# Initial credits and shifted thresholds for the reuse semaphores of the projection, attention and mixing phases

A Trainium2 kernel in raw Bass, reviewed for correctness before it was run.

## The reference

~~~python
import jax, jax.numpy as jnp
from jax import lax
import numpy as np
D_MODEL = 1024
BATCH = 1
SEQ = 2048
DEPTH = 1
N_HEADS = 8
QK_NOPE_DIM = 64
QK_ROPE_DIM = 32
QK_DIM = QK_NOPE_DIM + QK_ROPE_DIM
V_HEAD_DIM = 64
Q_LORA_RANK = 384
KV_LORA_RANK = 256
ROPE_THETA = 10000.0
Q_BLOCK = 128
CONV_CHANNELS = 512
CONV_WIDTH = 31
FFN_HIDDEN = -(-8 * D_MODEL // (3 * 256)) * 256
N_MOD = 6
EPS = 1e-6
NEG_INF = -1e30
IN_WIDTHS = (Q_LORA_RANK, KV_LORA_RANK, QK_ROPE_DIM, 2 * CONV_CHANNELS, D_MODEL, D_MODEL)
SPLIT_IDX = (Q_LORA_RANK,
             Q_LORA_RANK + KV_LORA_RANK,
             Q_LORA_RANK + KV_LORA_RANK + QK_ROPE_DIM,
             Q_LORA_RANK + KV_LORA_RANK + QK_ROPE_DIM + 2 * CONV_CHANNELS,
             Q_LORA_RANK + KV_LORA_RANK + QK_ROPE_DIM + 2 * CONV_CHANNELS + D_MODEL)
IN_WIDTH = sum(IN_WIDTHS)
kernel_name = "hybrid_mla_conformer_adaln_block"
def rms_norm(x, gain):
    xf = x.astype(jnp.float32)
    y = xf * lax.rsqrt(jnp.mean(xf * xf, axis=-1, keepdims=True) + EPS)
    return (y * gain.astype(jnp.float32)).astype(x.dtype)
def layer_norm(x, gain, bias):
    xf = x.astype(jnp.float32)
    mu = jnp.mean(xf, axis=-1, keepdims=True)
    xc = xf - mu
    y = xc * lax.rsqrt(jnp.mean(xc * xc, axis=-1, keepdims=True) + EPS)
    return (y * gain.astype(jnp.float32) + bias.astype(jnp.float32)).astype(x.dtype)
def rope_tables(positions, dtype):
    inv_freq = ROPE_THETA ** (-jnp.arange(0, QK_ROPE_DIM, 2, dtype=jnp.float32) / QK_ROPE_DIM)
    ang = positions.astype(jnp.float32)[..., None] * inv_freq
    return jnp.cos(ang).astype(dtype), jnp.sin(ang).astype(dtype)
def apply_rope(t, cos, sin):
    t1, t2 = jnp.split(t, 2, axis=-1)
    return jnp.concatenate([t1 * cos - t2 * sin, t2 * cos + t1 * sin], axis=-1)
def mla_attention(q_nope, q_rope, k_nope, k_rope, v):
    seq = q_nope.shape[1]
    scale = QK_DIM ** -0.5
    outs = []
    for i in range(seq // Q_BLOCK):
        s0, s1 = i * Q_BLOCK, (i + 1) * Q_BLOCK
        logits = (jnp.einsum('bqhd,bkhd->bhqk', q_nope[:, s0:s1], k_nope[:, :s1])
                  + jnp.einsum('bqhr,bkr->bhqk', q_rope[:, s0:s1], k_rope[:, :s1]))
        logits = logits.astype(jnp.float32) * scale
        causal = (s0 + jnp.arange(Q_BLOCK))[:, None] >= jnp.arange(s1)[None, :]
        probs = jax.nn.softmax(jnp.where(causal, logits, NEG_INF), axis=-1).astype(v.dtype)
        outs.append(jnp.einsum('bhqk,bkhd->bqhd', probs, v[:, :s1]))
    return jnp.concatenate(outs, axis=1)
def causal_depthwise_conv(u, w, b):
    rhs = w.astype(u.dtype)[:, None, :]
    y = lax.conv_general_dilated(u, rhs, window_strides=(1,), padding=[(CONV_WIDTH - 1, 0)],
                                 dimension_numbers=('NWC', 'WIO', 'NWC'),
                                 feature_group_count=u.shape[-1])
    return y + b
def hybrid_layer(x, c_act, cos, sin, w_ada, b_ada, g_mix, w_in, g_q, w_uq, g_kv, w_ukv, w_o_attn,
                 w_dw, b_dw, g_cn, b_cn, w_pw2, w_out, g_ffn, w_gu, w_down):
    bsz, seq, _ = x.shape
    mod = (c_act @ w_ada + b_ada)[:, None, :]
    sh1, sc1, gt1, sh2, sc2, gt2 = jnp.split(mod, N_MOD, axis=-1)
    h = rms_norm(x, g_mix) * (1 + sc1) + sh1
    proj = h @ w_in
    q_lat, kv_lat, k_rope, glu_in, gate_a, gate_b = jnp.split(proj, SPLIT_IDX, axis=-1)
    q = (rms_norm(q_lat, g_q) @ w_uq).reshape(bsz, seq, N_HEADS, QK_DIM)
    q_nope = q[..., :QK_NOPE_DIM]
    q_rope = apply_rope(q[..., QK_NOPE_DIM:], cos[:, :, None, :], sin[:, :, None, :])
    k_rope = apply_rope(k_rope, cos, sin)
    kv = (rms_norm(kv_lat, g_kv) @ w_ukv).reshape(bsz, seq, N_HEADS, QK_NOPE_DIM + V_HEAD_DIM)
    k_nope, v = kv[..., :QK_NOPE_DIM], kv[..., QK_NOPE_DIM:]
    attn = mla_attention(q_nope, q_rope, k_nope, k_rope, v).reshape(bsz, seq, N_HEADS * V_HEAD_DIM)
    y_attn = attn @ w_o_attn
    glu_a, glu_b = jnp.split(glu_in, 2, axis=-1)
    u = causal_depthwise_conv(glu_a * jax.nn.sigmoid(glu_b), w_dw, b_dw)
    y_conv = jax.nn.silu(layer_norm(u, g_cn, b_cn)) @ w_pw2
    y = jax.nn.sigmoid(gate_a) * y_attn + jax.nn.sigmoid(gate_b) * y_conv
    x = x + gt1 * (y @ w_out)
    h = rms_norm(x, g_ffn) * (1 + sc2) + sh2
    g, up = jnp.split(h @ w_gu, 2, axis=-1)
    x = x + gt2 * ((jax.nn.silu(g) * up) @ w_down)
    return x
def setup_inputs(seed: int = 0) -> dict:
    key = jax.random.key(seed)
    ks = jax.random.split(key, 24)
    f32 = jnp.float32
    L, D = DEPTH, D_MODEL
    def w(k, shape, fan_in, mult=1.0):
        return jax.random.normal(k, shape, f32) * (mult * fan_in ** -0.5)
    def gain(k, shape):
        return 1.0 + 0.02 * jax.random.normal(k, shape, f32)
    def bias(k, shape):
        return 0.01 * jax.random.normal(k, shape, f32)
    x = jax.random.normal(ks[0], (BATCH, SEQ, D), f32)
    c = jax.random.normal(ks[1], (BATCH, D), f32)
    offset = jax.random.randint(ks[2], (BATCH, 1), 0, 1024, dtype=jnp.int32)
    positions = offset + jnp.arange(SEQ, dtype=jnp.int32)[None, :]
    return {
        "x": x,
        "c": c,
        "positions": positions,
        "w_ada": w(ks[3], (L, D, N_MOD * D), D, 0.5),
        "b_ada": bias(ks[4], (L, N_MOD * D)),
        "g_mix": gain(ks[5], (L, D)),
        "w_in": w(ks[6], (L, D, IN_WIDTH), D),
        "g_q": gain(ks[7], (L, Q_LORA_RANK)),
        "w_uq": w(ks[8], (L, Q_LORA_RANK, N_HEADS * QK_DIM), Q_LORA_RANK),
        "g_kv": gain(ks[9], (L, KV_LORA_RANK)),
        "w_ukv": w(ks[10], (L, KV_LORA_RANK, N_HEADS * (QK_NOPE_DIM + V_HEAD_DIM)), KV_LORA_RANK),
        "w_o_attn": w(ks[11], (L, N_HEADS * V_HEAD_DIM, D), N_HEADS * V_HEAD_DIM),
        "w_dw": w(ks[12], (L, CONV_WIDTH, CONV_CHANNELS), CONV_WIDTH),
        "b_dw": bias(ks[13], (L, CONV_CHANNELS)),
        "g_cn": gain(ks[14], (L, CONV_CHANNELS)),
        "b_cn": bias(ks[15], (L, CONV_CHANNELS)),
        "w_pw2": w(ks[16], (L, CONV_CHANNELS, D), CONV_CHANNELS),
        "w_out": w(ks[17], (L, D, D), D),
        "g_ffn": gain(ks[18], (L, D)),
        "w_gu": w(ks[19], (L, D, 2 * FFN_HIDDEN), D),
        "w_down": w(ks[20], (L, FFN_HIDDEN, D), FFN_HIDDEN),
        "g_final": gain(ks[21], (D,)),
    }
def reference(x, c, positions, w_ada, b_ada, g_mix, w_in, g_q, w_uq, g_kv, w_ukv, w_o_attn,
              w_dw, b_dw, g_cn, b_cn, w_pw2, w_out, g_ffn, w_gu, w_down, g_final):
    cos, sin = rope_tables(positions, x.dtype)
    c_act = jax.nn.silu(c)
    for l in range(DEPTH):
        x = hybrid_layer(x, c_act, cos, sin, w_ada[l], b_ada[l], g_mix[l], w_in[l], g_q[l], w_uq[l],
                         g_kv[l], w_ukv[l], w_o_attn[l], w_dw[l], b_dw[l], g_cn[l], b_cn[l],
                         w_pw2[l], w_out[l], g_ffn[l], w_gu[l], w_down[l])
    return rms_norm(x, g_final)
_drawn_inputs = setup_inputs
def setup_inputs(seed=0):
    import zlib
    import numpy as np
    out = dict(_drawn_inputs(seed))
    spreads = {}
    factors = {'b_ada': 6.121,
     'g_mix': 8.0,
     'g_q': 8.0,
     'w_uq': 3.972,
     'g_kv': 8.0,
     'b_dw': 42.768,
     'g_cn': 32.76,
     'b_cn': 60.264,
     'g_ffn': 8.0,
     'g_final': 7.35}
    for name, (base, spread) in spreads.items():
        noise = np.random.default_rng([zlib.crc32(name.encode()), seed]).standard_normal(out[name].shape)
        drawn = base * np.exp(spread * noise) if base else spread * noise
        out[name] = __import__('jax').numpy.asarray(drawn.astype(out[name].dtype))
    for name, factor in factors.items():
        out[name] = (out[name] * factor).astype(out[name].dtype)
    return out
~~~

## The kernel before

This version passed the check below.

Parts that the change does not touch are left out, as marked.

~~~python
import math
from contextlib import ExitStack
from types import SimpleNamespace
import concourse.bass as bass
from concourse import mybir
F32 = mybir.dt.float32
F32R = mybir.dt.float32r
I32 = mybir.dt.int32
ALU = mybir.AluOpType
ACT = mybir.ActivationFunctionType
AX_X = mybir.AxisListType.X
P = 128
D = 1024
SEQ = 2048
HEADS = 8
NOPE = 64
ROPE = 32
QK = NOPE + ROPE
VD = 64
QL = 384
KVL = 256
CONV = 512
TAPS = 31
HID = 2816
EPS = 1e-6
ROPE_THETA = 10000.0
DT = D // P
T = 512
GROUPS = SEQ // T
TT = T // P
QT, KT, CT, HT = QL // P, KVL // P, CONV // P, HID // P
IN_GLU = QL + KVL + ROPE
IN_GATE = IN_GLU + 2 * CONV
V_BADA, V_GMIX, V_GFFN, V_GQ, V_GKV, V_GCN, V_BCN, V_BDW, V_C = 0, 48, 56, 64, 67, 69, 73, 77, 81
V_ROWS = V_C + DT
SH1, SC1, GT1, SH2, SC2, GT2 = (s * DT for s in range(6))
def open_tensors(ctx, nc, phase):
    def sb(name, shape, dt=F32):
        return ctx.enter_context(nc.sbuf_tensor(f"{phase}_{name}", shape, dt))
    def sem(name):
        return ctx.enter_context(nc.semaphore(f"{phase}_{name}"))
    return sb, sem
def modulation(nc, w, k):
    with ExitStack() as ctx:
# ... lines 45 to 66 left out
        STEPS = 2 * DT
        with nc.Block() as block:
# ... lines 69 to 124 left out
            def _(dve):
# ... lines 126 to 169 left out
                dve.scalar_tensor_tensor(k.a1[:, :], k.mod[:, SC1:SC1 + DT], 1.0, k.vec[:, V_GMIX:V_GMIX + DT],
                                         ALU.add, ALU.mult).then_inc(mod_done, 1)
def seeded(eng, *sems, by=2):
    for s in sems:
        eng.sem_inc(s, by)
# ... lines 175 to 178 left out
def project(nc, w, k):
    JOBS = QT + KT + 1 + 2 * CT
    ITEMS = 6 + 4 + 4
    LAT = QT + KT
    GLU = LAT + 1
    with ExitStack() as ctx:
# ... lines 185 to 221 left out
        BANK_TURN, BANK_ACT, BANK_DVE, BANK_ITEM = 0, 2, 4, 6
        SUMS_AFTER = 6
        AFTER = {10: range(0, 3), 11: range(3, 6), 12: range(6, 10), 13: range(10, 14)}
        SWAP = [(i + ROPE // 2) % ROPE for i in range(ROPE)]
        ACT_USES = GLU + CT
        UP = QT + KT
# ... lines 228 to 244 left out
        with nc.Block() as block:
            @block.sync
            def _(sp):
                uq = w["w_uq"][0].rearrange("(a p) (h e) -> a p h e", p=P, e=QK)
                ukv = w["w_ukv"][0].rearrange("(a p) (h e) -> a p h e", p=P, e=NOPE + VD)
                for a in range(UP):
# ... lines 251 to 257 left out
                    sp.dma_start(up_raw[:, split:split + HEADS * rest].rearrange("p (h e) -> p h e", h=HEADS),
                                 src[:, :, NOPE:]).then_inc(up_loaded, 16)
                with sp.Fori(0, GROUPS) as g:
                    for j in range(JOBS):
# ... lines 262 to 279 left out
            def _(act):
# ... lines 281 to 298 left out
                def store_item(g, n):
# ... lines 300 to 306 left out
                    else:
                        dst = k.v_dram[bass.ds(g * T + (n - 10) * P, P)]
                        src = stage[:, n % 2, :].bitcast(F32)
                    act.dma_start(dst, src).then_inc(item_stored[n % 2], 16)
                def store_u(g, c):
                    act.wait_ge(u_done, done(g * CT + c))
                    act.dma_start(k.u_dram[c * P:(c + 1) * P, bass.ds(g * T + TAPS - 1, T)], ub[:, c % 2])\
                        .then_inc(u_stored[c % 2], 16)
                def body(g, last):
                    for f in range(DT):
# ... lines 317 to 322 left out
                        load_x(g + 1)
                    pending = []
                    for j in range(JOBS):
                        if j + 2 < JOBS:
                            hi(g * JOBS + j + 2, g * (JOBS // 2) + j // 2 + 2, j)
                        elif not last:
                            hi(g * JOBS + j + 2, g * (JOBS // 2) + j // 2 + 2, j)
                        act.wait_ge(job_done, done(g * JOBS + j))
                        if j < GLU:
                            act.wait_ge(kr_step, g * 6)
                            if j < LAT:
                                act.wait_ge(lat_lo, g * LAT)
                            act.activation(lat[:, j, :], ps[:, job_bank(j), :], ACT.Copy).then_inc(act_bank_free, 1)
                            if j < LAT:
                                act.wait_ge(act_bank_free, done(g * (ACT_USES) + j))
                                act.activation(sq[:, j, :], lat[:, j, :], ACT.Square).then_inc(lat_squared, 1)
                        elif by_act(j):
                            c = (j - GLU) // 2
                            act.wait_ge(u_done, turn(g * CT + c))
                            act.activation(sig[:, c % 2, :], ps[:, job_bank(j), :], ACT.Sigmoid)\
                                .then_inc(act_bank_free, 1)
                        else:
                            store_u(g, (j - GLU) // 2)
                        if j == SUMS_AFTER:
                            for i, width in enumerate((QL, KVL)):
                                act.wait_ge(lat_summed, g * 2 + i + 1)
                                act.wait_ge(lat_lo, g * LAT)
                                act.activation(rb[:, i, :], ps[:, BANK_TURN + i, :], ACT.Sqrt, bias=k.eps[:, :],
                                               scale=1.0 / width).then_inc(turn_bank_free, 1)
                            act.wait_ge(kr_step, g * 6 + 6)
                            act.dma_start(k.kr_dram[:, :, bass.ds(g * T, T)], kr[NOPE:QK].bitcast(F32)).then_inc(kr_stored, 16)
                            if not last:
                                x_stats(g + 1)
                        for n in AFTER.get(j, ()):
                            num = g * ITEMS + n
                            act.wait_ge(item_done, num + 1)
                            act.wait_ge(item_lo, turn(num))
                            act.activation(it[:, n % 2, :], ps[:, BANK_ITEM + n % 2, :], ACT.Copy)\
                                .then_inc(item_copied, 1)
# ... lines 362 to 365 left out
                for a in range(UP):
                    act.wait_ge(up_loaded, (a + 1) * 32)
                    wide, dst = (HEADS * QK, wuq[:, a]) if a < QT else (D, wukv[:, a - QT])
                    act.activation(dst[:, 0], up_raw[:, 0:wide], ACT.Copy).then_inc(up_hi, 1)
                    if a == 0:
                        load_x(0)
                x_stats(0)
                for j in range(2):
                    hi(j, 1, j)
                groups(act, body)
                for i in range(2):
                    act.wait_ge(item_stored[i], 16 * (1 + GROUPS * ITEMS // 2))
                    act.wait_ge(u_stored[i], 16 * (1 + GROUPS * CT // 2))
                act.wait_ge(kr_stored, 16 * GROUPS)
            @block.tensor
            def _(pe):
                seeded(pe, job_done)
                def body(g, last):
                    pe.wait_ge(x_scaled, (g + 1) * TT)
                    for f in range(DT):
                        pe.wait_ge(turn_bank_free, turn(g * (DT + 2) + f))
                        for t in range(TT):
                            ins = pe.transpose(ps[:, BANK_TURN + f % 2, t * P:(t + 1) * P],
                                               xtok[:, t, f * P:(f + 1) * P], k.ident[:, :])
                        ins.then_inc(x_turned, 1)
                    for j in range(JOBS):
# ... lines 392 to 403 left out
                        if j == SUMS_AFTER:
                            for i, tiles in enumerate((range(QT), range(QT, LAT))):
                                pe.wait_ge(lat_squared, g * LAT + tiles[-1] + 1)
                                pe.wait_ge(turn_bank_free, turn(g * (DT + 2) + DT + i))
                                for f in tiles:
                                    ins = pe.matmul(ps[:, BANK_TURN + i, :], k.ones[:, :], sq[:, f, :],
                                                    start=(f == tiles[0]), stop=(f == tiles[-1]))
                                ins.then_inc(lat_summed, 1)
                        for n in AFTER.get(j, ()):
                            item(g, n)
                def item(g, n):
                    pe.wait_ge(item_copied, turn(g * ITEMS + n))
                    pe.wait_ge(lat_lo, g * LAT + (QT if n < 6 else LAT))
                    out = ps[:, BANK_ITEM + n % 2, :]
                    tiles = range(QT) if n < 6 else range(KT)
                    for f in tiles:
                        for s, m in ((0, 0), (0, 1), (1, 0)):
                            if n < 6:
                                lhs, rhs = wuq[:, f, s, n * P:(n + 1) * P], latn[:, f, m, :]
                            elif n < 10:
                                lhs, rhs = wukv[:, f, s, (n - 6) * P:(n - 5) * P], latn[:, QT + f, m, :]
                            else:
                                lhs = latn[:, QT + f, s, (n - 10) * P:(n - 9) * P]
                                rhs = wukv[:, f, m, HEADS * NOPE:]
                            ins = pe.matmul(out, lhs, rhs, start=(f == 0 and s == m == 0),
                                            stop=(f == tiles[-1] and s == 1))
                    ins.then_inc(item_done, 1)
                pe.wait_ge(up_lo, UP)
                groups(pe, body)
            @block.vector
            def _(dve):
                seeded(dve, h_lo, u_done, item_lo)
                seeded(dve, *u_stored, *item_stored, by=16)
                def scale_x(g):
                    dve.wait_ge(x_std, g + 1)
                    dve.reciprocal(rstd[:, :], rstd[:, :]).then_inc(x_rstd, 1)
                    dve.wait_ge(x_rstd, g + 1)
                    for t in range(TT):
                        dve.tensor_scalar(xtok[:, t, :], xtok[:, t, :], rstd[:, t:t + 1], None, ALU.mult)\
                            .then_inc(x_scaled, 1)
                def latents(g):
                    for i in range(2):
                        dve.wait_ge(turn_bank_free, done(g * (DT + 2) + DT + i))
                        dve.reciprocal(rb[:, i, :], rb[:, i, :]).then_inc(lat_rstd, 1)
                    for f in range(LAT):
                        dve.wait_ge(lat_rstd, g * 2 + (1 if f < QT else 2))
                        dve.scalar_tensor_tensor(lat[:, f, :], lat[:, f, :], k.vec[:, V_GQ + f:V_GQ + f + 1],
                                                 rb[:, 0 if f < QT else 1, :], ALU.mult, ALU.mult)\
                            .then_inc(lat_normed, 1)
                        dve.wait_ge(lat_normed, g * LAT + f + 1)
                        dve.tensor_copy(latn[:, f, 0, :], lat[:, f, :]).then_inc(lat_hi, 1)
                        dve.wait_ge(lat_hi, g * LAT + f + 1)
                        dve.tensor_tensor(latn[:, f, 1, :], lat[:, f, :], latn[:, f, 0, :].bitcast(F32), ALU.subtract)\
                            .then_inc(lat_lo, 1)
                def rotate(t, tmp, part, sem_, base):
                    cos, sin = k.cos[part, g_cols[0]], k.sin[part, g_cols[0]]
                    scaled, swapped = tmp
# ... lines 461 to 466 left out
                    dve.wait_ge(sem_, base + 4)
                g_cols = [None]
                def body(g, last):
                    g_cols[0] = bass.ds(g * T, T)
                    for f in range(DT):
                        dve.wait_ge(turn_bank_free, done(g * (DT + 2) + f))
                        dve.tensor_copy(h[:, f, 0, :], hb[:, f % 2, :]).then_inc(h_hi, 1)
                        dve.wait_ge(h_hi, g * DT + f + 1)
                        dve.tensor_tensor(h[:, f, 1, :], hb[:, f % 2, :], h[:, f, 0, :].bitcast(F32), ALU.subtract)\
                            .then_inc(h_lo, 1)
                    for j in range(JOBS):
                        if j == LAT:
                            dve.wait_ge(act_bank_free, done(g * ACT_USES + LAT))
                            dve.wait_ge(kr_stored, g * 16)
                            t = lat[NOPE:QK, LAT, :]
                            rotate(t, (rot[NOPE:QK, 0, :], rot[NOPE:QK, 1, :]), slice(NOPE, QK), kr_step, g * 6)
                            dve.tensor_copy(kr[NOPE:QK, 0, :], t).then_inc(kr_step, 1)
                            dve.wait_ge(kr_step, g * 6 + 5)
                            dve.tensor_tensor(kr[NOPE:QK, 1, :], t, kr[NOPE:QK, 0, :].bitcast(F32), ALU.subtract)\
                                .then_inc(kr_step, 1)
                        if not by_act(j):
                            c = (j - GLU) // 2
                            dve.wait_ge(act_bank_free, done(g * ACT_USES + act_use(j - 1)))
                            dve.wait_ge(job_done, done(g * JOBS + j))
                            dve.wait_ge(u_stored[c % 2], 16 * (g * (CT // 2) + c // 2 + 1))
                            dve.tensor_tensor(ub[:, c % 2, :], ps[:, job_bank(j), :], sig[:, c % 2, :], ALU.mult)\
                                .then_inc(u_done, 1)
# ... lines 494 to 497 left out
                        for n in AFTER.get(j, ()):
# ... lines 499 to 501 left out
                            if n in (4, 5):
                                rotate(t, (rot[:, 0, :], rot[:, 1, :]), slice(0, P), item_rot, g * 8 + (n - 4) * 4)
                            dve.wait_ge(item_stored[n % 2], 16 * (g * (ITEMS // 2) + n // 2 + 1))
                            if n < 10:
                                st = stage[:, n % 2, :].rearrange("p (a t) -> p a t", a=2)
# ... lines 507 to 516 left out
def attend(nc, w, k):
    NG = SEQ // T
    CHUNKS = TT * NG * (NG + 1) // 2
    BLOCKS = SEQ // P
    UNITS = CHUNKS
    upto = [TT * n * (n + 1) // 2 for n in range(NG + 1)]
    SCALE = float(QK) ** -0.5
    with ExitStack() as ctx:
# ... lines 525 to 555 left out
        BANK_S, BANK_T, BANK_O, BANK_MOD = 0, 4, 6, 7
# ... lines 557 to 568 left out
        EVENTS = list(events())
# ... lines 570 to 581 left out
        with nc.Block() as block:
            @block.sync
            def _(sp):
                for s in range(2):
                    sp.dma_start(key[NOPE:QK, s].bitcast(F32), k.kr_dram).then_inc(rope_loaded, 16)
                def body(pair, s, head):
                    sp.wait_ge(out_summed, head * NG + NG)
                    rows = bass.ds(head * NOPE, NOPE)
                    sp.dma_start(key[0:NOPE, s].bitcast(F32), k.kn_dram[rows]).then_inc(head_loaded[s], 16)
                    sp.dma_start(qry[0:NOPE, s].bitcast(F32), k.qn_dram[rows]).then_inc(head_loaded[s], 16)
                    sp.dma_start(qry[NOPE:QK, s].bitcast(F32), k.qr_dram[bass.ds(head * ROPE, ROPE)])\
                        .then_inc(head_loaded[s], 16)
# ... lines 594 to 596 left out
                    if s == 0:
                        for f in range(DT):
                            sp.wait_ge(acc_done, turn(pair * DT + f))
                            sp.dma_start(wada[:, f % 2], w["w_ada"][0, f * P:(f + 1) * P, bass.ds((pair + 2) * D, D)])\
                                .then_inc(wada2_loaded[f % 2], 16)
                heads(sp, body)
            @block.gpsimd
            def _(pool):
                seeded(pool, acc_done)
                pool.memset(mask_f[:, :], 0.0).then_inc(mask_cleared, 1)
                pool.wait_ge(mask_cleared, 1)
                pool.affine_select(out=mask_f[:, :], in_=mask_f[:, :], compare_op=ALU.is_ge, fill=-1e30,
                                   base=0, pattern=[[-1, P]], channel_multiplier=1).then_inc(mask_made, 1)
                def mod_step(pair, f):
                    n = pair * DT + f
                    pool.wait_ge(wada2_loaded[f % 2], 16 * (pair * (DT // 2) + f // 2 + 1))
                    dst = acc if f == 0 else part
                    if f == 0:
                        pool.wait_ge(acc_summed, pair)
                    pool.sem_inc(wait_passed, 1)
                    pool.tensor_scalar(dst[:, :], wada[:, f % 2], k.c_act[:, f:f + 1], 1.0, ALU.mult, ALU.mult)\
                        .then_inc(prod_done, 1)
                    pool.wait_ge(prod_done, n + 1)
                    if f:
                        pool.tensor_tensor(acc[:, :], acc[:, :], part[:, :], ALU.add).then_inc(acc_done, 1)
                        pool.wait_ge(acc_done, done(n))
                    else:
                        pool.sem_inc(acc_done, 1)
                def body(pair, s, head):
                    i = 0
                    for kind, n, b in EVENTS:
# ... lines 628 to 639 left out
            def _(act):
# ... lines 641 to 644 left out
                def store(head, n):
                    act.wait_ge(out_lo, head * NG + n + 1)
                    act.dma_start(k.attn_dram[bass.ds(head * VD, VD), :, n * T:(n + 1) * T],
                                  ostage[:, n % 2].bitcast(F32)).then_inc(out_stored[n % 2], 16)
                def body(pair, s, head):
                    for kind, n, b in EVENTS:
                        if kind == "block":
# ... lines 652 to 675 left out
                            act.activation(ot[:, :], ps[VD:P, BANK_O, :], ACT.Copy).then_inc(out_moved, 1)
                    store(head, NG - 1)
                heads(act, body)
                for i in range(2):
                    act.wait_ge(out_stored[i], 16 * (1 + HEADS * NG // 2))
            @block.tensor
            def _(pe):
                seeded(pe, prob_turned, by=UNITS)
                seeded(pe, unit_done, by=4)
                pe.wait_ge(consts_set, 2)
                pe.wait_ge(rope_loaded, 32)
                def scores(s, head, n, b):
                    i = n * TT + b
                    for c in range(n + 1):
                        wd = width(n, b, c)
                        bank = BANK_S + (chunk_of[n, b] + c) % 4
                        pe.wait_ge(chunk_used, turn(head * CHUNKS + chunk_of[n, b] + c))
                        for q, m in ((0, 0), (0, 1), (1, 0)):
                            ins = pe.matmul(ps[:, bank, 0:wd], qry[0:QK, s, q, i * P:(i + 1) * P],
                                            key[0:QK, s, m, c * T:c * T + wd], start=(q == m == 0),
                                            stop=(q == 1 and c < n))
                        if c == n:
# ... lines 698 to 720 left out
                def body(pair, s, head):
                    pe.wait_ge(head_loaded[s], 64 * (pair + 1))
                    waiting = None
                    for kind, n, b in EVENTS:
                        if kind == "block":
                            scores(s, head, n, b)
                        elif kind == "unit":
                            turn_probs(head, n, b)
                            if waiting:
                                values(s, head, *waiting)
                            waiting = n, b
                        else:
                            values(s, head, *waiting)
                            waiting = None
                    if s == 1:
                        pe.wait_ge(acc_done, done(pair * DT + DT - 1))
                        pe.wait_ge(mod_added, pair)
                        for m in range(DT):
                            ins = pe.matmul(ps[:, BANK_MOD, m:m + 1], acc[:, m * P:(m + 1) * P], k.ones[:, 0:1],
                                            start=True, stop=True)
                        ins.then_inc(acc_summed, 1)
                heads(pe, body)
            @block.vector
            def _(dve):
                seeded(dve, out_summed, by=8)
                seeded(dve, rsum_done, by=4)
                seeded(dve, pt_lo)
                seeded(dve, prob_ready, by=4)
                seeded(dve, *out_stored, by=16)
                MULTI = BLOCKS - TT
                def row_max(head, n, b):
                    blk = head * BLOCKS + n * TT + b
                    for c in range(n + 1):
                        num = head * CHUNKS + chunk_of[n, b] + c
                        wd = width(n, b, c)
                        dve.wait_ge(chunk_done, num + 1)
                        dve.reduce_max(cmax[:, b, c:c + 1], ps[:, BANK_S + (chunk_of[n, b] + c) % 4, 0:wd], AX_X)\
# ... lines 758 to 760 left out
                    if n:
                        src = bmax[:, b:b + 1]
                        dve.reduce_max(src, cmax[:, b, 0:n + 1], AX_X).then_inc(block_max, 1)
                        dve.wait_ge(block_max, head * MULTI + (n - 1) * TT + b + 1)
                    dve.tensor_scalar(nmax[:, b:b + 1], src, -SCALE, None, ALU.mult).then_inc(nmax_done, 1)
                def row_sum(head, n, b):
                    blk = head * BLOCKS + n * TT + b
# ... lines 768 to 775 left out
                def body(pair, s, head):
                    summed = None
                    for kind, n, b in EVENTS:
                        if kind == "block":
# ... lines 780 to 783 left out
                            if b == TT - 1:
                                row_sum(head, *summed)
                                summed = None
                        elif kind == "unit":
                            u = upto[n] + b
# ... lines 789 to 795 left out
                            dve.wait_ge(out_moved, num + 1)
                            dve.tensor_tensor(of[:, :], ps[0:VD, BANK_O, :], ot[:, :], ALU.add).then_inc(out_summed, 1)
                            dve.wait_ge(out_summed, num + 1 + 8)
                            dve.wait_ge(out_stored[n % 2], 16 * (head * (NG // 2) + n // 2 + 1))
                            dve.tensor_copy(ostage[:, n % 2, 0, :], of[:, :]).then_inc(out_hi, 1)
                            dve.wait_ge(out_hi, num + 1)
                            dve.tensor_tensor(ostage[:, n % 2, 1, :], of[:, :], ostage[:, n % 2, 0, :].bitcast(F32),
                                              ALU.subtract).then_inc(out_lo, 1)
                    if s == 1:
                        dve.wait_ge(acc_summed, pair + 1)
                        cols = bass.ds((pair + 2) * DT, DT)
                        dve.tensor_tensor(k.mod[:, cols], ps[:, BANK_MOD, 0:DT], k.vec[:, cols], ALU.add)\
                            .then_inc(mod_added, 1)
                heads(dve, body)
def mix(nc, w, k, out):
    PARTS = ((0, 12), (12, 10))
    assert sum(n for _, n in PARTS) == HT
    GATES, MERGE, OUT = 2 * DT, DT, DT
    BASE = {"gates": 0, "merge": GATES, "out": GATES + MERGE}
# ... lines 815 to 819 left out
    JOBS = n
    ACT_BASE = {"gates": 0, ("up", 0): GATES, ("up", 1): GATES + PARTS[0][1]}
    ACT_USES = GATES + HT
    DVE_BASE = {"turn": 0, "merge": DT, "out": 3 * DT, ("up", 0): 4 * DT}
# ... lines 824 to 826 left out
    DVE_USES = DVE_BASE["down", 1] + DT
    BANK_TURN, BANK_SUM, BANK_ACT, BANK_DVE = 0, 2, 4, 6
    WINDOW = T + TAPS - 1
    CONV_STEPS = CT * TAPS
    with ExitStack() as ctx:
# ... lines 832 to 872 left out
        with nc.Block() as block:
# ... lines 874 to 951 left out
            def _(act):
# ... lines 953 to 1062 left out
                for i in range(2):
                    act.wait_ge(o_stored[i], 16 * (1 + GROUPS * TT // 2))
            @block.tensor
            def _(pe):
                seeded(pe, s.job_done)
                def product(bank, parity, tiles, moving, first=True, last=True, wait=None):
                    for f in tiles:
                        if wait:
                            wait(f)
                        for st, m in ((0, 0), (0, 1), (1, 0)):
                            ins = pe.matmul(ps[:, bank, :], wt[:, parity, st, f, :], moving(f, m),
# ... lines 1074 to 1087 left out
                def body(g, first, last):
# ... lines 1089 to 1107 left out
                    with pe.Fori(0, DT) as m:
                        for i in range(2):
                            pe.wait_ge(s.w_lo, done(g * JOBS + 2 * m + i))
                            pe.wait_ge(s.act_free, turn(g * ACT_USES + 2 * m + i))
                            wait = (lambda f: pe.wait_ge(s.h_lo, done(g * DT + f))) if i == 0 else None
                            product(BANK_ACT + i, i, range(DT), lambda f, m: h[:, f, m, :], wait=wait)\
                                .then_inc(s.job_done, 1)
                    if first:
                        mean(g)
                        variance(g)
                    with pe.Fori(0, MERGE // 2) as mm:
                        pe.wait_ge(s.attn_loaded, 16 * CT * (g + 1))
                        for i in range(2):
# ... lines 1121 to 1123 left out
                            pe.wait_ge(s.dve_free, turn(use))
                            product(BANK_DVE, i, range(CT), lambda f, m: attn[:, f, m, :])
                            pe.wait_ge(s.z_lo, (g + 1) * CT)
                            pe.wait_ge(s.dve_free, turn(use + 1))
                            product(BANK_DVE + 1, i, range(CT, DT), lambda f, m: z[:, f - CT, m, :])\
                                .then_inc(s.job_done, 1)
                    with pe.Fori(0, OUT // 2) as mm:
                        for i in range(2):
                            m = 2 * mm + i
                            pe.wait_ge(s.w_lo, done(g * JOBS + BASE["out"] + m))
                            pe.wait_ge(s.dve_free, turn(g * DVE_USES + DVE_BASE["out"] + m))
                            wait = (lambda f: pe.wait_ge(s.y_lo, g * DT + f + 1)) if i == 0 else None
                            product(BANK_DVE + i, i, range(DT), lambda f, m: y[:, f, m, :], wait=wait)\
                                .then_inc(s.job_done, 1)
                    pe.wait_ge(s.x1_summed, done(g * DT + DT - 1))
                    pe.matmul(ps[:, BANK_SUM, :], k.ones[:, :], tmp[:, 2, :], start=True, stop=True)\
                        .then_inc(s.f_summed, 1)
                    for p, (begin, num) in enumerate(PARTS):
                        with pe.Fori(0, num // 2) as tt:
                            for a in range(2):
                                t = 2 * tt + a
                                for i in range(2):
# ... lines 1146 to 1148 left out
                                    else:
                                        pe.wait_ge(s.dve_free, turn(g * DVE_USES + DVE_BASE["up", p] + t))
                                    wait = (lambda f: pe.wait_ge(s.h2_lo, g * DT + f + 1)) if p == a == i == 0 else None
                                    product((BANK_DVE if i else BANK_ACT) + a, i, range(DT),
                                            lambda f, m: h[:, f, m, :], wait=wait).then_inc(s.job_done, 1)
                        with pe.Fori(0, DT // 2) as mm:
                            for a in range(2):
                                m = 2 * mm + a
                                pe.wait_ge(s.dve_free, turn(g * DVE_USES + DVE_BASE["down", p] + m))
                                for i in range(2):
                                    pe.wait_ge(s.w_lo, done(g * JOBS + BASE["down", p] + 2 * m + i))
                                    at = i * num // 2
                                    if a == 0:
                                        pe.wait_ge(s.a_lo, done(g * HT + begin + at + num // 2 - 1))
                                    product(BANK_DVE + a, i, range(num // 2), lambda f, m: hid[:, at + f, m, :],
                                            first=(i == 0), last=(i == 1)).then_inc(s.job_done, 1)
                    pe.wait_ge(s.dve_free, done(g * DVE_USES + DVE_USES - 1))
# ... lines 1166 to 1168 left out
                            pe.wait_ge(s.o_scaled, g * TT + t - 1)
                        for f in range(DT):
                            ins = pe.transpose(ps[:, b + f // TT, (f % TT) * P:(f % TT + 1) * P],
                                               x1[:, f, t * P:(t + 1) * P], k.ident[:, :])
                        ins.then_inc(s.o_turned, 1)
                groups(pe, body)
            @block.vector
            def _(dve):
                seeded(dve, s.h_lo, s.dve_free, s.x1_summed, s.a_lo)
                seeded(dve, *o_stored, by=16)
                def scale_x(g):
                    dve.wait_ge(s.x_std, g + 1)
                    dve.reciprocal(rstd[:, :], rstd[:, :]).then_inc(s.x_rstd, 1)
                    dve.wait_ge(s.x_rstd, g + 1)
                    for t in range(TT):
                        dve.tensor_scalar(xn[:, t, :], xtok[:, t, :], rstd[:, t:t + 1], None, ALU.mult)\
                            .then_inc(s.x_scaled, 1)
                def conv_first(g, pair):
                    for i in range(2):
                        c = 2 * pair + i
                        dve.tensor_scalar(cacc[:, c, :], cu[:, c, 0:T], k.wdw[:, c, 0:1], k.vec[:, V_BDW + c:V_BDW + c + 1],
                                          ALU.mult, ALU.add).then_inc(s.conv_step, 1)
                def conv_tap(g, pair, tap):
                    for i in range(2):
                        c = 2 * pair + i
                        dve.wait_ge(s.conv_step, g * CONV_STEPS + pair * 2 * TAPS + 2 * tap + i - 1)
                        dve.scalar_tensor_tensor(cacc[:, c, :], cu[:, c, bass.ds(tap, T)], k.wdw[:, c, bass.ds(tap, 1)],
                                                 cacc[:, c, :], ALU.mult, ALU.add).then_inc(s.conv_step, 1)
# ... lines 1197 to 1218 left out
                def body(g, first, last):
# ... lines 1220 to 1230 left out
                    if first:
                        dve.wait_ge(s.u_loaded, 16)
                        for pair in range(CT // 2):
                            conv_first(g, pair)
                            with dve.Fori(0, (TAPS - 1) // 6) as i:
                                for j in range(6):
                                    conv_tap(g, pair, i * 6 + j + 1)
                        ln_centre(g)
                    ln_finish(g)
                    with dve.Fori(0, MERGE // 2) as mm:
                        for a in range(2):
                            m = 2 * mm + a
                            use = g * DVE_USES + DVE_BASE["merge"] + 2 * m
                            dve.wait_ge(s.job_done, done(g * JOBS + BASE["merge"] + m))
                            dve.wait_ge(s.y_lo, g * DT + m)
                            for i in range(2):
                                dve.tensor_tensor(tmp[:, i, :], ps[:, BANK_DVE + i, :], one(gate, 2 * m + i), ALU.mult)\
                                    .then_inc(s.dve_free, 1)
                            dve.wait_ge(s.dve_free, done(use + 1))
                            dve.tensor_tensor(tmp[:, 0, :], tmp[:, 0, :], tmp[:, 1, :], ALU.add).then_inc(s.y_sum, 1)
                            dve.wait_ge(s.y_sum, g * DT + m + 1)
                            y_hi = y[:, bass.ds(m, 1), 0, :].rearrange("p a t -> p (a t)")
                            y_lo = y[:, bass.ds(m, 1), 1, :].rearrange("p a t -> p (a t)")
                            dve.tensor_copy(y_hi, tmp[:, 0, :]).then_inc(s.y_hi, 1)
                            dve.wait_ge(s.y_hi, g * DT + m + 1)
                            dve.tensor_tensor(y_lo, tmp[:, 0, :], y_hi.bitcast(F32), ALU.subtract).then_inc(s.y_lo, 1)
                    dve.wait_ge(s.a_lo, done(g * HT - 1))
                    dve.memset(tmp[:, 2, :], 0.0).then_inc(s.sum_cleared, 1)
# ... lines 1259 to 1324 left out
def layer(nc, w, out):
    with ExitStack() as ctx:
        k = SimpleNamespace()
        k.ps = ctx.enter_context(nc.psum_tensor("ps", [P, 8, T], F32))
        def keep(name, shape):
            return ctx.enter_context(nc.sbuf_tensor(name, shape, F32))
# ... lines 1331 to 1338 left out
        k.u_dram = nc.dram_tensor("u_dram", [CONV, TAPS - 1 + SEQ], F32).ap()
        k.qn_dram = nc.dram_tensor("qn_dram", [HEADS * NOPE, 2, SEQ], F32).ap()
        k.qr_dram = nc.dram_tensor("qr_dram", [HEADS * ROPE, 2, SEQ], F32).ap()
        k.kn_dram = nc.dram_tensor("kn_dram", [HEADS * NOPE, 2, SEQ], F32).ap()
        k.kr_dram = nc.dram_tensor("kr_dram", [ROPE, 2, SEQ], F32).ap()
        k.v_dram = nc.dram_tensor("v_dram", [SEQ, HEADS * 2 * VD], F32).ap()
        k.attn_dram = nc.dram_tensor("attn_dram", [HEADS * VD, 2, SEQ], F32).ap()
        with nc.sbuf_tensor("cos", [P, SEQ], F32) as k.cos, nc.sbuf_tensor("sin", [P, SEQ], F32) as k.sin:
# ... lines 1347 to 1350 left out
_NAMES = ["x", "c", "positions", "w_ada", "b_ada", "g_mix", "w_in", "g_q", "w_uq", "g_kv", "w_ukv", "w_o_attn",
          "w_dw", "b_dw", "g_cn", "b_cn", "w_pw2", "w_out", "g_ffn", "w_gu", "w_down", "g_final"]
def kernel(**inputs):
# ... lines 1354 to 1362 left out
    for name in _NAMES + ["rope_const"]:
        a = _np.ascontiguousarray(inputs[name]) if name in inputs else rope_const
        arrays[f"in_{name}"] = a
        w[name] = nc.dram_tensor(f"in_{name}", a.shape, _mybir.dt.from_np(a.dtype), kind="ExternalInput").ap()
    out = nc.dram_tensor("out", (1, SEQ, D), F32, kind="ExternalOutput").ap()
# ... lines 1368 to 1371 left out
~~~

## The change

Several buffer-reuse waits asked for a count of zero on their first trip. The change gives those semaphores (`kr_step`, `lat_lo`, `kr_stored`, `acc_summed`, `mod_added`, `s.y_lo`) an initial credit through `seeded`, as many other reuse semaphores already have. Every wait on them is raised by the same credit: one for compute semaphores, sixteen for the DMA one. The order of the work itself is meant to stay the same.

~~~diff
--- before.py
+++ after.py
@@ -328,11 +328,11 @@
                         elif not last:
                             hi(g * JOBS + j + 2, g * (JOBS // 2) + j // 2 + 2, j)
                         act.wait_ge(job_done, done(g * JOBS + j))
                         if j < GLU:
-                            act.wait_ge(kr_step, g * 6)
+                            act.wait_ge(kr_step, 1 + g * 6)
                             if j < LAT:
-                                act.wait_ge(lat_lo, g * LAT)
+                                act.wait_ge(lat_lo, 1 + g * LAT)
                             act.activation(lat[:, j, :], ps[:, job_bank(j), :], ACT.Copy).then_inc(act_bank_free, 1)
                             if j < LAT:
                                 act.wait_ge(act_bank_free, done(g * (ACT_USES) + j))
                                 act.activation(sq[:, j, :], lat[:, j, :], ACT.Square).then_inc(lat_squared, 1)
@@ -345,12 +345,12 @@
                             store_u(g, (j - GLU) // 2)
                         if j == SUMS_AFTER:
                             for i, width in enumerate((QL, KVL)):
                                 act.wait_ge(lat_summed, g * 2 + i + 1)
-                                act.wait_ge(lat_lo, g * LAT)
+                                act.wait_ge(lat_lo, 1 + g * LAT)
                                 act.activation(rb[:, i, :], ps[:, BANK_TURN + i, :], ACT.Sqrt, bias=k.eps[:, :],
                                                scale=1.0 / width).then_inc(turn_bank_free, 1)
-                            act.wait_ge(kr_step, g * 6 + 6)
+                            act.wait_ge(kr_step, 1 + g * 6 + 6)
                             act.dma_start(k.kr_dram[:, :, bass.ds(g * T, T)], kr[NOPE:QK].bitcast(F32)).then_inc(kr_stored, 16)
                             if not last:
                                 x_stats(g + 1)
                         for n in AFTER.get(j, ()):
@@ -375,9 +375,9 @@
                 groups(act, body)
                 for i in range(2):
                     act.wait_ge(item_stored[i], 16 * (1 + GROUPS * ITEMS // 2))
                     act.wait_ge(u_stored[i], 16 * (1 + GROUPS * CT // 2))
-                act.wait_ge(kr_stored, 16 * GROUPS)
+                act.wait_ge(kr_stored, 16 * (1 + GROUPS))
             @block.tensor
             def _(pe):
                 seeded(pe, job_done)
                 def body(g, last):
@@ -412,9 +412,9 @@
                         for n in AFTER.get(j, ()):
                             item(g, n)
                 def item(g, n):
                     pe.wait_ge(item_copied, turn(g * ITEMS + n))
-                    pe.wait_ge(lat_lo, g * LAT + (QT if n < 6 else LAT))
+                    pe.wait_ge(lat_lo, 1 + g * LAT + (QT if n < 6 else LAT))
                     out = ps[:, BANK_ITEM + n % 2, :]
                     tiles = range(QT) if n < 6 else range(KT)
                     for f in tiles:
                         for s, m in ((0, 0), (0, 1), (1, 0)):
@@ -432,9 +432,10 @@
                 groups(pe, body)
             @block.vector
             def _(dve):
                 seeded(dve, h_lo, u_done, item_lo)
-                seeded(dve, *u_stored, *item_stored, by=16)
+                seeded(dve, kr_step, lat_lo, by=1)
+                seeded(dve, *u_stored, *item_stored, kr_stored, by=16)
                 def scale_x(g):
                     dve.wait_ge(x_std, g + 1)
                     dve.reciprocal(rstd[:, :], rstd[:, :]).then_inc(x_rstd, 1)
                     dve.wait_ge(x_rstd, g + 1)
@@ -476,13 +477,13 @@
                             .then_inc(h_lo, 1)
                     for j in range(JOBS):
                         if j == LAT:
                             dve.wait_ge(act_bank_free, done(g * ACT_USES + LAT))
-                            dve.wait_ge(kr_stored, g * 16)
+                            dve.wait_ge(kr_stored, 16 * (1 + g))
                             t = lat[NOPE:QK, LAT, :]
-                            rotate(t, (rot[NOPE:QK, 0, :], rot[NOPE:QK, 1, :]), slice(NOPE, QK), kr_step, g * 6)
+                            rotate(t, (rot[NOPE:QK, 0, :], rot[NOPE:QK, 1, :]), slice(NOPE, QK), kr_step, 1 + g * 6)
                             dve.tensor_copy(kr[NOPE:QK, 0, :], t).then_inc(kr_step, 1)
-                            dve.wait_ge(kr_step, g * 6 + 5)
+                            dve.wait_ge(kr_step, 1 + g * 6 + 5)
                             dve.tensor_tensor(kr[NOPE:QK, 1, :], t, kr[NOPE:QK, 0, :].bitcast(F32), ALU.subtract)\
                                 .then_inc(kr_step, 1)
                         if not by_act(j):
                             c = (j - GLU) // 2
@@ -611,9 +612,9 @@
                     n = pair * DT + f
                     pool.wait_ge(wada2_loaded[f % 2], 16 * (pair * (DT // 2) + f // 2 + 1))
                     dst = acc if f == 0 else part
                     if f == 0:
-                        pool.wait_ge(acc_summed, pair)
+                        pool.wait_ge(acc_summed, 1 + pair)
                     pool.sem_inc(wait_passed, 1)
                     pool.tensor_scalar(dst[:, :], wada[:, f % 2], k.c_act[:, f:f + 1], 1.0, ALU.mult, ALU.mult)\
                         .then_inc(prod_done, 1)
                     pool.wait_ge(prod_done, n + 1)
@@ -681,8 +682,9 @@
             @block.tensor
             def _(pe):
                 seeded(pe, prob_turned, by=UNITS)
                 seeded(pe, unit_done, by=4)
+                seeded(pe, acc_summed, by=1)
                 pe.wait_ge(consts_set, 2)
                 pe.wait_ge(rope_loaded, 32)
                 def scores(s, head, n, b):
                     i = n * TT + b
@@ -733,9 +735,9 @@
                             values(s, head, *waiting)
                             waiting = None
                     if s == 1:
                         pe.wait_ge(acc_done, done(pair * DT + DT - 1))
-                        pe.wait_ge(mod_added, pair)
+                        pe.wait_ge(mod_added, 1 + pair)
                         for m in range(DT):
                             ins = pe.matmul(ps[:, BANK_MOD, m:m + 1], acc[:, m * P:(m + 1) * P], k.ones[:, 0:1],
                                             start=True, stop=True)
                         ins.then_inc(acc_summed, 1)
@@ -744,8 +746,9 @@
             def _(dve):
                 seeded(dve, out_summed, by=8)
                 seeded(dve, rsum_done, by=4)
                 seeded(dve, pt_lo)
+                seeded(dve, mod_added, by=1)
                 seeded(dve, prob_ready, by=4)
                 seeded(dve, *out_stored, by=16)
                 MULTI = BLOCKS - TT
                 def row_max(head, n, b):
@@ -801,9 +804,9 @@
                             dve.wait_ge(out_hi, num + 1)
                             dve.tensor_tensor(ostage[:, n % 2, 1, :], of[:, :], ostage[:, n % 2, 0, :].bitcast(F32),
                                               ALU.subtract).then_inc(out_lo, 1)
                     if s == 1:
-                        dve.wait_ge(acc_summed, pair + 1)
+                        dve.wait_ge(acc_summed, 1 + pair + 1)
                         cols = bass.ds((pair + 2) * DT, DT)
                         dve.tensor_tensor(k.mod[:, cols], ps[:, BANK_MOD, 0:DT], k.vec[:, cols], ALU.add)\
                             .then_inc(mod_added, 1)
                 heads(dve, body)
@@ -1131,9 +1134,9 @@
                         for i in range(2):
                             m = 2 * mm + i
                             pe.wait_ge(s.w_lo, done(g * JOBS + BASE["out"] + m))
                             pe.wait_ge(s.dve_free, turn(g * DVE_USES + DVE_BASE["out"] + m))
-                            wait = (lambda f: pe.wait_ge(s.y_lo, g * DT + f + 1)) if i == 0 else None
+                            wait = (lambda f: pe.wait_ge(s.y_lo, done(g * DT + f, 1))) if i == 0 else None
                             product(BANK_DVE + i, i, range(DT), lambda f, m: y[:, f, m, :], wait=wait)\
                                 .then_inc(s.job_done, 1)
                     pe.wait_ge(s.x1_summed, done(g * DT + DT - 1))
                     pe.matmul(ps[:, BANK_SUM, :], k.ones[:, :], tmp[:, 2, :], start=True, stop=True)\
@@ -1174,8 +1177,9 @@
                 groups(pe, body)
             @block.vector
             def _(dve):
                 seeded(dve, s.h_lo, s.dve_free, s.x1_summed, s.a_lo)
+                seeded(dve, s.y_lo, by=1)
                 seeded(dve, *o_stored, by=16)
                 def scale_x(g):
                     dve.wait_ge(s.x_std, g + 1)
                     dve.reciprocal(rstd[:, :], rstd[:, :]).then_inc(s.x_rstd, 1)
@@ -1241,9 +1245,9 @@
                         for a in range(2):
                             m = 2 * mm + a
                             use = g * DVE_USES + DVE_BASE["merge"] + 2 * m
                             dve.wait_ge(s.job_done, done(g * JOBS + BASE["merge"] + m))
-                            dve.wait_ge(s.y_lo, g * DT + m)
+                            dve.wait_ge(s.y_lo, done(g * DT + m - 1, 1))
                             for i in range(2):
                                 dve.tensor_tensor(tmp[:, i, :], ps[:, BANK_DVE + i, :], one(gate, 2 * m + i), ALU.mult)\
                                     .then_inc(s.dve_free, 1)
                             dve.wait_ge(s.dve_free, done(use + 1))
~~~

## The check

The check is the build for the chip, then a run in the instruction-level simulator with its race detector on. The run must end, and the outputs must be finite and agree with the reference within bounds. The ways it can end:

A. it passes
B. a data race: two accesses to the same memory (SBUF, PSUM or DRAM) that nothing orders, a PSUM bank conflict among them
C. a semaphore race: a wait that different increments can meet, or an increment or clear that is not ordered with a wait and can change what the wait sees
D. deadlock or hang: instructions wait on each other for ever, whether the build finds the cycle, the simulator stops, or the run times out
E. NaN or inf turns up in an output or on the way
F. wrong values: finite, but they differ from the reference by more than the check allows
G. a read of memory that was never written or still holds another tile's data, or an access out of bounds
H. the build refuses the kernel: no space, an operand or instruction that the hardware rules do not allow, or a check of the builder such as low-precision accumulation
I. the chip stops the program with an error

## The review, before the run

The data path is untouched. Every matmul, copy, DMA, shape, dtype and bank is as before. What can break is a credit without its matching shift, a shift without its credit, or a credit that is not ordered with the other increments.

**`kr_stored`** deserves the closest look, because two kinds of agent raise it.
- DVE adds 16 at the start of its block. Each ACT-issued DMA of `kr` adds 16 on completion, as the Trainium skill's page "DMA: Bandwidth & Descriptors" describes.
- The DMA for g is issued after `act.wait_ge(kr_step, 1 + g * 6 + 6)`. DVE makes those increments after its seeds, so the seed always precedes the first DMA.
- DVE waits for `16 * (1 + g)`: 16 at g=0 (seed alone), 32 at g=1 (seed and DMA 0), 64 at g=3.
- DMA g+1 cannot be issued until DVE has passed its wait for DMA g, so partial completions cannot mix.
- The last wait, `16 * (1 + GROUPS)` = 80, equals the seed plus four DMAs.
- `u_stored` and `item_stored` already use this pattern.

**`kr_step`**
- Each group adds six: four in `rotate`, one copy, one subtract.
- With seed 1, group g begins at 1+6g. `rotate` gets base `1 + g * 6`, so its closing `base + 4` wait moves with it. The later waits are 1+6g+5 and 1+6g+6.
- ACT's reuse wait is 1+6g. At g=0 the seed meets it; at g=1 it asks for 7, the whole first group.
- The producer waits on a semaphore it also seeds, as `s.dve_free` already does.

**`lat_lo`**
- There are five increments per group, all by DVE. The two ACT waits become 1+5g.
- PE's item wait becomes 1+5g+3 for the q items and 1+5g+5 for the kv items.
- All three visible waits moved, and the latent hi/lo order is unchanged.

**`acc_summed`**
- PE seeds it before its waits on `consts_set` and `rope_loaded`, so the credit is not held up by them.
- PE then adds one per pair. Pool's wait before it overwrites `acc` is 1+pair; for pair 1 that is 2, the seed plus the first reduction.
- DVE's read of `BANK_MOD` waits for 1+pair+1, so the seed alone cannot release it.

**`mod_added`**
- DVE seeds it and DVE increments it. PE waits for 1+pair before it writes `BANK_MOD` again: 1 at first, then 2 after the first addition.
- There is no cycle. The first PE wait is met by the seed, and the DVE addition follows PE's matmul.

**`s.y_lo`**
- This one goes through `done(n, 1)`. The definition is not shown, but existing counts give `done(n)` = n+3 under the default seed of two.
- `done(n, 1)` should then be n+2, matching `seeded`'s `by` argument.
- PE's out wait becomes g·8+f+2, the seed plus f+1 results of the group.
- DVE's merge wait is `done(g * DT + m - 1, 1)` = g·8+m+1: 1 at g=m=0, and 2 at m=1 after the first subtraction. Within this group's `tmp` reuse, no slack was added.
- The transient −1 inside the expression matches the existing `done(g * HT - 1)`.

**Least trusted place:** the unseen definition of `done` together with any unshown wait on `s.y_lo`. A one-argument `done` would stop construction, and an unshifted wait would release one result early. The visible pairs are complete, and the out phase is also held by PE's wait over all eight `f`.

**Other checks**
- Register expressions such as `1 + g * 6` need reversed addition. Reversed multiplication is already used (`2 * mm + i`), so this is a small risk.
- No semaphore, tile or bank is added, so space is unaffected.
- The compute-semaphore seeds sit on the engine that makes the later increments, so no wait can be met by alternative increments.
- Arithmetic, initialisation and accumulation flags do not change, so there is no new source of NaN or wrong values.

Chances: A 88%, B 2%, C 3%, D 3%, E 0.5%, F 1%, G 0.5%, H 2%, I 0%.

Forecast: A

## The result

The version passed the check.

## Which parts matter

Each of these was run through the same check:

- the change without its part at lines 332 to 352 (from `act.wait_ge(kr_step, g * 6)`) of the kernel before: failed with a data race ("RaceCondition: Single-core race (core 0) / READ(project_kr) without proper synchronization with prior op WRITE(project_kr) which is DVE instruction #58, but this READ is only synchronized with DVE instructions through #57. The current op is SDMA packets on HWDGE queue of Activation (qActDynamicHW) engines 0,1,2,3,4,5,6,7,8,9,10,11,12,13,14,15 (#5 on engine 0). / Prior Instruction I-2387 : DVE TensorTensor wait:S[project_kr_step]>=R[DVE_tmp_2384] out=[dt.float32r@project_kr_set+66048:[[1024, 32], [1, 512]]] in=[dt.float32@project_lat_set+199168:[[3072, 32")
- the change without its part at lines 436 to 615 (from `seeded(dve, *u_stored, *item_stored, by=16)`) of the kernel before: deadlocked ("DeadlockException: Deadlock detected! / simulate(): machine quiescent with 41 timeline(s) still parked — deadlock: /   core 0 I-1211: parked on DeviceAcquire { device: Engine { engine: PE, component: WAIT_STAGE }, role: OTHER, parts: DeviceParts { mask: 65535, mode: 0 } }")
- the change without its part at lines 1135 to 1245 (from `wait = (lambda f: pe.wait_ge(s.y_lo, g * DT + f + 1)) if i == 0 else N`) of the kernel before: passed the check

## Why

The change leaves the work alone. It adds a credit to six semaphores and raises the waits on them by the same amount. What has to be checked is that every credit has its shift, every shift has its credit, and no wait can be met by a different increment than before.

**`kr_step`, reading `kr`.** DVE makes six increments per group: four in `rotate`, one from the copy, one from the subtraction into `kr[NOPE:QK, 1, :]`. With a credit of one, group g begins at 1+6g.
- `act.wait_ge(kr_step, 1 + g * 6 + 6)` therefore needs all six before ACT issues the DMA to `k.kr_dram`.
- The run without the part at lines 332 to 352 kept the credit and put back `g * 6 + 6`. That value is reached after only five increments, before the subtraction counts.
- It failed with the race this count predicts: the DMA reads `project_kr` ordered only through DVE instruction #57, while #58, a TensorTensor writing `project_kr`, is not ordered before the read.
- That part also holds two `lat_lo` waits and the first `kr_step` wait. The message names only the DMA read, so it does not show whether those waits fail alone.

**The credits themselves.** Before ACT's first copy into `lat` in its job loop stands `act.wait_ge(kr_step, 1 + g * 6)`, which asks for 1 at g=0, j=0. The increments to `kr_step` stand in DVE's `if j == LAT:` branch, after `dve.wait_ge(act_bank_free, done(g * ACT_USES + LAT))`. That wait needs ACT's copies up to j=5.
- Without a credit, ACT at j=0 waits for an increment that DVE cannot make until ACT has passed j=5. `lat_lo` is the same: its first wait asks for 1, and DVE normalises the latents only after the sums that follow ACT's copies.
- The run without the part at lines 436 to 615, which holds `seeded(dve, kr_step, lat_lo, by=1)`, deadlocked. The message shows a parked PE instruction and no semaphore name, so the tie to this cycle is read from the code. The same part holds the credit of `kr_stored`, DVE's shifted waits on `kr_step` and `kr_stored`, and Pool's `acc_summed` wait. ACT's last wait kept 80, which four stores without the credit (64) cannot reach, so that wait could not have been met either.

**`kr_stored`.** DVE adds 16 first, and each DMA adds 16 on completion. DVE waits for `16 * (1 + g)`, so at g=1 it needs the credit and the first DMA. The next DMA follows DVE's next six `kr_step` increments, so two stores are never in flight on this count. ACT's last wait, `16 * (1 + GROUPS)`, is 80, which is the credit plus four DMAs.

**`acc_summed` and `mod_added`.** PE credits the first and DVE the second. Pool's wait is 1+pair, DVE's is 1+pair+1 and PE's is 1+pair, so each keeps its old distance from the real increments. With the credit given and Pool's wait left at `pair`, that wait would be met at pair 1 by the credit alone and would itself no longer protect `acc`. The run without the part at lines 436 to 615 put Pool's wait back as well, but it deadlocked, so this effect was not seen.

**`s.y_lo`.** The old thresholds g·8+f+1 and g·8+m become g·8+f+2 and g·8+m+1, taking `done(n, 1)` as n+2. The run without the part at lines 1135 to 1245 reverts both waits and the credit together, and it passed. The credit here is thus not needed to pass the check. A half-reverted version was not run.

The evidence does not settle the separate effect of `kr_stored`, `acc_summed`, `mod_added` or PE's `lat_lo` wait. None was taken out alone.

## On a chip

By the Trainium skill's page "DMA: Bandwidth & Descriptors", an HWDGE transfer may raise its semaphore part-way before its data lands, and only the full 16 means completion. By the code, `kr_stored` is waited on in full multiples of 16 with one store in flight, which fits that account. The same page's rules also say that a DMA semaphore must be 0 at its first DMA use. The credit of 16 on `kr_stored` departs from that rule, as the earlier credits on `u_stored` and `item_stored` already did, and the simulator's pass does not show that a chip accepts it. No chip run is shown, so how credits made by `sem_inc` behave there rests on nothing shown beyond the earlier code's use of the same pattern.

## The review in hindsight

The review's forecast was right. The deciding step was to count each semaphore from its credit, as in "With seed 1, group g begins at 1+6g", and to follow every wait from there. The first run with a part left out bears out its warning, given there for `s.y_lo`, that "an unshifted wait would release one result early": the race came at the `kr_step` wait before the store of `kr`.

It gave `s.y_lo` the least trust because of the unseen `done` and any unshown wait on that semaphore. The passing full version closed that doubt, and the run with the `s.y_lo` part reverted passed as well. The two parts whose removal failed lie in the projection phase, apart from Pool's `acc_summed` wait at line 615, and the review had counted them correctly. It did not spell out that a missing credit on `kr_step` or `lat_lo` would stop ACT at its first copy into `lat`. That is an omission, not an error.

## What to carry to other kernels

When a semaphore gains an initial credit, list every wait on it on every engine, including a base passed into a helper such as `rotate`, and check that each rises by exactly that credit. With a credit of one, a wait left at its old value is met one increment early, and this showed up here as a data race; with the part holding the projection credits left out and the shifted waits on ACT and PE kept, the run deadlocked. Before giving a credit to a semaphore that DMAs raise, check it against the DMA page's statement that such a semaphore must be 0 at its first DMA use, which the credits on ACT's stores here depart from without failing the check. Reverting a credit and all its waits together should leave the order as it was; the `s.y_lo` run, which did this, passed.
